# A change to a kernel

A Trainium2 kernel in raw Bass. Each change is traced through the code before it is run; then its result is given, and at the end why.

## The inputs

From the reference program:

~~~python
D_MODEL = 1024
BATCH = 1
SEQ = 1024
DEPTH = 1
CHUNK = 64
Q_BLOCK = 128
D_PLE = 256
D_MIX = D_MODEL
RET_WIDTH = D_MIX // 2
RET_HEADS = 4
RET_HEAD_DIM = RET_WIDTH // RET_HEADS
MLA_HEADS = 4
MLA_NOPE_DIM = 128
MLA_ROPE_DIM = 64
MLA_V_DIM = (D_MIX - RET_WIDTH) // MLA_HEADS
MLA_QK_DIM = MLA_NOPE_DIM + MLA_ROPE_DIM
Q_LORA = 256
KV_LORA = 128
D_FF = -(-8 * D_MODEL // (3 * 256)) * 256
ROPE_BASE = 10000.0
RMS_EPS = 1e-6
GN_EPS = 1e-5
IN_SIZES = (RET_WIDTH, RET_WIDTH, RET_WIDTH, RET_WIDTH, Q_LORA, KV_LORA, MLA_ROPE_DIM)
IN_COLS = sum(IN_SIZES)
IN_SPLITS = tuple(int(v) for v in np.cumsum(IN_SIZES)[:-1])
kernel_name = "hybrid_retention_mla_block"
_drawn_inputs = setup_inputs
def setup_inputs(seed: int = 0) -> dict:
    key = jax.random.key(seed)
    ks = jax.random.split(key, 20)
    f32 = jnp.float32
    def w(k, shape, fan_in):
        return jax.random.normal(k, shape, f32) * (fan_in ** -0.5)
    def gain(k, shape):
        return 1.0 + 0.02 * jax.random.normal(k, shape, f32)
    start = jax.random.randint(ks[2], (BATCH, 1), 0, 4096, dtype=jnp.int32)
    positions = (start + jnp.arange(SEQ, dtype=jnp.int32)[None, :]).astype(jnp.int32)
    return {
        "x": jax.random.normal(ks[0], (BATCH, SEQ, D_MODEL), f32),
        "p": jax.random.normal(ks[1], (DEPTH, BATCH, SEQ, D_PLE), f32),
        "positions": positions,
        "mix_norm_g": gain(ks[3], (DEPTH, D_MODEL)),
        "w_in": w(ks[4], (DEPTH, D_MODEL, IN_COLS), D_MODEL),
        "q_norm_g": gain(ks[5], (DEPTH, Q_LORA)),
        "w_uq": w(ks[6], (DEPTH, Q_LORA, MLA_HEADS * MLA_QK_DIM), Q_LORA),
        "kv_norm_g": gain(ks[7], (DEPTH, KV_LORA)),
        "w_ukv": w(ks[8], (DEPTH, KV_LORA, MLA_HEADS * (MLA_NOPE_DIM + MLA_V_DIM)), KV_LORA),
        "w_o": w(ks[9], (DEPTH, D_MIX, D_MODEL), D_MIX),
        "ffn_norm_g": gain(ks[10], (DEPTH, D_MODEL)),
        "w_ffn_gate": w(ks[11], (DEPTH, D_MODEL, D_FF), D_MODEL),
        "w_ffn_up": w(ks[12], (DEPTH, D_MODEL, D_FF), D_MODEL),
        "w_ffn_down": w(ks[13], (DEPTH, D_FF, D_MODEL), D_FF),
        "ple_norm_g": gain(ks[14], (DEPTH, D_MODEL)),
        "w_ple_gate": w(ks[15], (DEPTH, D_MODEL, D_MODEL), D_MODEL),
        "w_ple_proj": w(ks[16], (DEPTH, D_PLE, D_MODEL), D_PLE),
        "final_norm_g": gain(ks[17], (D_MODEL,)),
    }
def setup_inputs(seed=0):
    import zlib
    import numpy as np
    out = dict(_drawn_inputs(seed))
    spreads = {}
    factors = {'mix_norm_g': 3.549,
     'q_norm_g': 8.0,
     'kv_norm_g': 8.0,
     'ffn_norm_g': 4.538,
     'ple_norm_g': 8.0,
     'final_norm_g': 2.872}
    for name, (base, spread) in spreads.items():
        noise = np.random.default_rng([zlib.crc32(name.encode()), seed]).standard_normal(out[name].shape)
        drawn = base * np.exp(spread * noise) if base else spread * noise
        out[name] = __import__('jax').numpy.asarray(drawn.astype(out[name].dtype))
    for name, factor in factors.items():
        out[name] = (out[name] * factor).astype(out[name].dtype)
    return out
~~~

## The kernel

This version passes the check below. Parts that the changes do not touch are left out, as marked.

~~~python
from contextlib import ExitStack
import numpy as np
import concourse.bass as bass
from concourse import mybir
F32 = mybir.dt.float32
F32R = mybir.dt.float32r
I32 = mybir.dt.int32
ALU = mybir.AluOpType
ACT = mybir.ActivationFunctionType
AXX = mybir.AxisListType.X
P = 128
S = 1024
D = 1024
T = S // P
K = D // P
CHUNK = 64
HEADS = 4
HD = 128
ROPE = 64
QL, KVL = 256, 128
MLA_IN = QL + KVL + ROPE
QK = HD + ROPE
# ... lines 23 to 26 left out
HALF = 512
EPS, GN_EPS = 1e-6, 1e-5
SCALE = float(QK) ** -0.5
MASKED = -3.0e38
# ... lines 31 to 35 left out
C_IDENT, C_INV, C_DEC = 0, P, P + 64
# ... lines 37 to 49 left out
        seen = (i[:, None] // CHUNK) <= (i[None, :] // CHUNK)
# ... lines 51 to 56 left out
def build(nc, t_in, out):
    ctx = ExitStack()
    with ctx:
        def sb(name, shape, dt=F32):
            return ctx.enter_context(nc.sbuf_tensor(name, shape, dt))
        def sem(name):
            return ctx.enter_context(nc.semaphore(name))
        X = sb("X", [P, T * D])
        HTH = sb("HTH", [P, K, S], F32R)
        HTL = sb("HTL", [P, K, S], F32R)
        WF = sb("WF", [P, 20480], F32R)
        RAW = sb("RAW", [P, 4096])
        TMP = sb("TMP", [P, 4096])
        TAB = sb("TAB", [P, 2, T, 64])
        CST = sb("CST", [P, C_END])
# ... lines 72 to 78 left out
        ST = sb("ST", [P, 128])
        GK = sb("GK", [P, 3 * K])
        PS = ctx.enter_context(nc.psum_tensor("PS", [P, 8, HALF], F32))
        ident = CST[:, C_IDENT:C_IDENT + P]
# ... lines 83 to 86 left out
        CKV = X[:, T * HALF:2 * T * HALF].rearrange("p (t n) -> p t n", t=T)
        VALL = CKV
        QDEC = GB[:, HALF:2 * HALF]
        def tmp(a, n):
            return TMP[:, a:a + n]
        def bank(b, n=HALF):
            return PS[:, b, 0:n]
# ... lines 94 to 106 left out
        s_att = sem("s_att")
# ... lines 108 to 117 left out
        def big(slot, part, k, n=HALF):
# ... lines 119 to 126 left out
        def split_hi(e, m, dst, src, more=0):
            arrived(e, m, more * 4)
            nc.scalar.copy(dst, src).then_inc(w_hi, 1)
        def split_lo(e, m, dst, hi, src, more=0):
# ... lines 131 to 142 left out
        def mixed_hi(gains, g, c, src, n=HALF):
# ... lines 144 to 147 left out
        def mixed_lo(gains, g, c, src, n=HALF):
# ... lines 149 to 153 left out
        def product(dst, tile, slot, n=HALF, before=None):
# ... lines 155 to 204 left out
            def turned(t):
                if t >= 4:
                    e.wait_ge(s_e[t % 4], 16)
                if t >= 5:
                    e.wait_ge(n_mix.lo, 10 if t == 7 else 2 * (t - 5) + 2)
                e.dma_start(rows_turned(t), t_in["x_turned"][t]).then_inc(s_e[t % 4], 16)
# ... lines 211 to 309 left out
        def latent_squares(e, t):
# ... lines 311 to 317 left out
            nc.scalar.activation(SINK_KV, b[:, QL:QL + KVL], ACT.Square, scale=r,
                                 accum_out=ST[:, 17 + 2 * t:18 + 2 * t]).then_inc(ckv_out, 1)
# ... lines 320 to 421 left out
        r_scores, r_probs, r_okv = sem("r_scores"), sem("r_probs"), sem("r_okv")
# ... lines 423 to 427 left out
        gn_stats, gn_rstd, gn_rows, r_done = (sem("gn_stats"), sem("gn_rstd"),
                                                       sem("gn_rows"), sem("r_done"))
        NR = HEADS * T
# ... lines 431 to 439 left out
        B_T, B_S, B_KV = 0, 1, 3
# ... lines 441 to 458 left out
        def latents_turn(e, t):
            if t == 0:
                e.wait_ge(lat_rope, 5)
                e.wait_ge(lat_rows, 3 * T)
            else:
                e.wait_ge(lat_lo, t)
            for k in range(4):
                last = nc.tensor.transpose(PS[:, 7, k * P:k * P + P], CKV[:, t, k * P:k * P + P], ident)
            last.then_inc(lat_turned, 1)
        def latents_hi(e, t):
            if t == 0:
# ... lines 470 to 473 left out
        def latents_lo(e, t):
            e.wait_ge(lat_hi, t + 1)
            d = slice(t * P, t * P + P)
            nc.vector.tensor_tensor(CT[1][:, :, d], bank(7).rearrange("p (k n) -> p k n", k=4),
                                    CT[0][:, :, d].bitcast(F32), ALU.subtract).then_inc(lat_lo, 1)
        QUERY_BANK, VALUE_BANK = (4, 7) * 4, (5, 0) * 4
        TURN_BANK = (1, 2, 3, 6, 1, 6, 4, 7)
# ... lines 481 to 487 stand in the diff
            three(bank(QUERY_BANK[t], 256), [([CT[x][:, k, tok] for x in range(2)], [WR[y][:, k] for y in range(2)])
                                             for k in range(2)]).then_inc(b_q, 1)
        def latent_values(e, t):
            free, count = ((z_out, 2 * NR), (qk_out, NR))[t] if t < 2 else (b_v_out, t - 1)
            e.wait_ge(free, count)
            tok = slice(t * P, t * P + P)
            three(bank(VALUE_BANK[t]), [([CT[x][:, 2, tok] for x in range(2)], WV)]).then_inc(b_v, 1)
        def rotary_turn(e, t):
            free, count = ((r_probs, NR), (gn_rows, NR - 1), (r_state, states_before(NR)), (gn_rows, NR),
                           (b_qr, 1), (b_qr, 4), (b_ab, 14), (b_ab, 16))[t]
            e.wait_ge(b_qs, t + 1)
            e.wait_ge(free, count)
            for h in range(HEADS):
                last = nc.tensor.transpose(PS[:, TURN_BANK[t], h * P:h * P + P], QS[t % 2][:, h * P:h * P + P], ident)
            last.then_inc(b_turn, 1)
# ... lines 503 to 518 left out
        def rotary_high(e, t, engine):
            e.wait_ge(b_rot, 2 * t + 2)
            if t == 0:
                e.wait_ge(qd_out, NR)
            elif t == 1:
                e.wait_ge(r_probs, NR)
            else:
                e.wait_ge(b_turn, t - 1)
            high = QS[t % 2].rearrange("p (h n) -> p h n", h=HEADS)[:, :, 0:64].bitcast(F32R)
            engine(high, QRF[t % 2].rearrange("p (h n) -> p h n", h=HEADS)).then_inc(b_qh, 1)
        def rotary_low(e, t):
            e.wait_ge(b_qh, t + 1)
            qs = QS[t % 2].rearrange("p (h n) -> p h n", h=HEADS)
            nc.vector.tensor_tensor(qs[:, :, 64:128], QRF[t % 2].rearrange("p (h n) -> p h n", h=HEADS), qs[:, :, 0:64],
                                    ALU.subtract).then_inc(b_qs, 1)
        def value_rows(e, t):
            e.wait_ge(b_v, t + 1)
            nc.scalar.copy(VALL[:, t], bank(VALUE_BANK[t])).then_inc(b_v_out, 1)
        def rotary_rows(e, t):
            e.wait_ge(b_turn, t + 1)
            nc.scalar.copy(QRA[:, :, t * P:t * P + P],
                           bank(TURN_BANK[t]).rearrange("p (h n) -> p h n", h=HEADS)).then_inc(b_qr, 1)
        def pe_2(e):
            e.wait_ge(s_ident, 16)
            for s in range(NR + 3):
                if s < 5:
                    e.wait_ge(lat_rows, 3 * (1, 3, 4, 6, 7)[s])
                if s < NR:
                    if s % T == 0:
                        e.wait_ge(w_lo, M_RET + 4 * (s // T + 1))
                    if s >= 2:
                        e.wait_ge(z_out, 2 * (s - 1))
                    product(bank(4 + s % 2), s % T, s // T % 2).then_inc(z_proj, 1)
                elif s == NR:
# ... lines 553 to 555 left out
                if 0 <= u < NR:
                    e.wait_ge(rot, 3 * u + 2)
                    if u:
                        e.wait_ge(qk_out, u)
                    nc.tensor.transpose(PS[:, B_T, 0:P], Z(u)[:, 0:P], ident)
# ... lines 561 to 566 stand in the diff
                    if u:
                        e.wait_ge(r_probs, u)
                    nc.tensor.matmul(bank(B_S, P), QKT[u % 2][:, P:2 * P], QKT[u % 2][:, 0:P],
# ... lines 570 to 591 left out
                    latent_values(e, 1)
            rotary_turn(e, 0)
        def act_2(e):
            for s in range(NR + 1):
                if s < NR:
                    e.wait_ge(z_proj, s + 1)
                    if s >= 4:
                        e.wait_ge(r_done, s - 3)
                        e.wait_ge(r_okv, s - 3)
                    b = PS[:, 4 + s % 2]
                    r = rstd_of(0, s % T)
                    nc.scalar.activation(Z(s)[:, 0:3 * P], b[:, 0:3 * P], ACT.Copy, scale=r).then_inc(z_out, 1)
                    nc.scalar.activation(Z(s)[:, 3 * P:4 * P], b[:, 3 * P:4 * P], ACT.Silu, scale=r).then_inc(z_out, 1)
# ... lines 605 to 624 left out
        def pool_2(e):
            e.wait_ge(s_const, 16 * 4)
            for s in range(NR + 3):
# ... lines 628 to 642 left out
                if 0 <= u < NR:
# ... lines 644 to 652 left out
                    nc.gpsimd.tensor_tensor(RET[:, u % T, head * HD:(head + 1) * HD], ON[u % 2],
                                            Z(u)[:, 3 * P:4 * P], ALU.mult).then_inc(r_done, 1)
        def dve_2(e):
            e.wait_ge(s_sin, 2)
            e.wait_ge(s_const, 16 * 5)
            for s in range(NR + 3):
                if s < NR:
                    z = Z(s)[:, 0:2 * P].rearrange("p (g n) -> p g n", g=4)
                    ab = AB.rearrange("p (x g n) -> p x g n", x=2, g=4)
                    e.wait_ge(z_out, 2 * s + 2)
                    if s:
                        e.wait_ge(rot, 3 * s - 1)
                    for x, table in enumerate((COS, SIN)):
                        w = table[:, s % T].unsqueeze(1).to_broadcast([P, 4, 64])
                        nc.vector.tensor_tensor(ab[:, x], z, w, ALU.mult).then_inc(rot_ab, 1)
# ... lines 668 to 717 left out
        lat_turned, lat_hi, lat_lo = sem("lat_turned"), sem("lat_hi"), sem("lat_lo")
# ... lines 719 to 727 stand in the diff
        a_vh = sem("a_vh")
# ... lines 729 to 747 stand in the diff
                for n, (x, y) in enumerate(((0, 0), (0, 1), (1, 0))):
                    last = nc.tensor.matmul(dst, a[x], b[y], start=(i + n == 0), stop=(i == len(pairs) - 1 and n == 2))
# ... lines 750 to 760 stand in the diff
                    e.wait_ge(b_qs, T)
                else:
# ... lines 763 to 797 stand in the diff
                    rotary_high(e, t - 2, nc.scalar.copy)
                if t >= 4:
                    rotary_rows(e, t - 4)
# ... lines 801 to 809 stand in the diff
                rotary_low(e, t - 2)
# ... lines 811 to 819 stand in the diff
        def pe_3a(e):
# ... lines 821 to 1068 stand in the diff
                if t >= 4:
                    e.wait_ge(rt_lo, t - 3)
                for k in range(4):
                    last = nc.tensor.transpose(PS[:, (t + 2) % 4, k * P:k * P + P], RET[:, t, k * P:k * P + P], ident)
                last.then_inc(rt_turned, 1)
        def act_retention_hi(e, tiles):
            for t in tiles:
                e.wait_ge(rt_turned, t + 1)
                nc.scalar.copy(HTH[:, 0:4, t * P:t * P + P],
                               bank((t + 2) % 4).rearrange("p (k n) -> p k n", k=4)).then_inc(rt_hi, 1)
        def dve_retention_lo(e, tiles):
            for t in tiles:
                e.wait_ge(rt_hi, t + 1)
                d = slice(t * P, t * P + P)
                nc.vector.tensor_tensor(HTL[:, 0:4, d], bank((t + 2) % 4).rearrange("p (k n) -> p k n", k=4),
                                        HTH[:, 0:4, d].bitcast(F32), ALU.subtract).then_inc(rt_lo, 1)
# ... lines 1085 to 1124 left out
        def part(name, y):
# ... lines 1126 to 1151 left out
            return 1 if j % 2 else 5
# ... lines 1153 to 1161 stand in the diff
            sp_out_weights(e, 1, M_WO1, (2, 3))
            e.wait_ge(rt_turned, T)
            for t in range(4):
                e.dma_start(X3[:, t, :], t_in["x"][t * P:(t + 1) * P, :]).then_inc(s_x[t], 16)
            e.wait_ge(a_pv, NR)
            e.dma_start(GB[:, :], t_in["ffn_norm_g"].partition_broadcast(P)).then_inc(s_gain, 16)
# ... lines 1168 to 1178 left out
        def out_product(e, n):
            half, i = n // T, n % T
            t = ORD[i] if half else i
            e.wait_ge(rt_lo, t + 1)
            if n == 0:
                e.wait_ge(o_w_lo, HEADS)
                e.wait_ge(a_o_lo, NR - 1)
            if n == 1:
                e.wait_ge(a_pt, NR)
            if n == 3:
                e.wait_ge(a_o_lo, NR)
            if n >= 4:
                e.wait_ge(o_added, n - 2 if n in (8, 9) else n - 3)
            product(out_bank(n), t, 1 - half).then_inc(o_done, 1)
        def pe_4(e):
# ... lines 1194 to 1199 left out
            def first_block(q, which, ks, last_k):
                dst = two(bank(4 + 2 * q + which))
# ... lines 1202 to 1235 left out
        def ffn_squares(e, i):
# ... lines 1237 to 1240 left out
            nc.scalar.activation(HTH[:, :, t * P:t * P + P], X3[:, t, :].rearrange("p (k n) -> p k n", k=K), ACT.Square,
                                 accum_out=ST[:, 48 + i:49 + i]).then_inc(n_ffn.squares, 1)
# ... lines 1243 to 1854 left out
            def turn(t):
                if t in (4, 6):
                    ple_turn(e, t // 2 - 2)
# ... lines 1858 to 1897 left out
        LAST_SUM = ST[:, 84:85]
# ... lines 1899 to 1983 left out
        def act_6(e):
# ... lines 1985 to 2024 left out
            for i in range(2):
# ... lines 2026 to 2028 left out
                nc.scalar.activation(tmp(2048, n), X3[:, T - 1, HALF + i * n:HALF + i * n + n], ACT.Square, scale=D ** -0.5,
                                     accum_out=LAST_SUM if i else ST[:, 112 + T - 1:112 + T]).then_inc(n_out.squares, 1)
            e.wait_ge(n_out.rstd, 2 * T + 2)
            e.wait_ge(g_last, 2)
            nc.scalar.activation(raw(T - 1)[:, HALF:D], raw(T - 1)[:, HALF:D], ACT.Copy,
                                 scale=rstd_of(96, T - 1)).then_inc(g_last, 1)
            e.wait_ge(g_last, 3)
            e.dma_start(out[(T - 1) * P:T * P, HALF:D], raw(T - 1)[:, HALF:D]).then_inc(s_out[3], 16)
        def squares_half(e, half, t):
# ... lines 2038 to 2042 left out
            nc.scalar.activation(tmp(2048, HALF), X3[:, t, half * HALF:(half + 1) * HALF], ACT.Square, scale=D ** -0.5,
                                 accum_out=ST[:, 96 + 16 * half + t:97 + 16 * half + t]).then_inc(n_out.squares, 1)
# ... lines 2045 to 2126 left out
        def pe_6(e):
            for u in range(2 * T):
                half, t = u // T, u % T
                tok = slice(t * P, t * P + P)
# ... lines 2131 to 2207 left out
def kernel(x, p, positions, mix_norm_g, w_in, q_norm_g, w_uq, kv_norm_g, w_ukv, w_o,
# ... lines 2209 to 2213 left out
    arrays = {
        "x": np.asarray(x)[0],
# ... lines 2216 to 2222 stand in the diff
        "q_norm_g": np.asarray(q_norm_g)[0],
        "kv_norm_g": np.asarray(kv_norm_g)[0], "ffn_norm_g": np.asarray(ffn_norm_g)[0],
        "final_norm_g": np.asarray(final_norm_g),
# ... lines 2226 to 2230 left out
    maps, t_in = {}, {}
    for name, a in arrays.items():
        a = np.ascontiguousarray(a)
        maps["in_" + name] = a
        t_in[name] = nc.dram_tensor("in_" + name, a.shape, mybir.dt.from_np(a.dtype), kind="ExternalInput").ap()
# ... lines 2236 to 2239 left out
~~~

## The check

Each version is built for the chip and then run in the instruction-level simulator with its race detector on. The run must end, and the outputs must be finite and agree with the reference within bounds. A version can fail by a data race, a semaphore race, a deadlock, NaN or inf, wrong values, a read of memory that it has not written, or a refusal by the build. The simulator fills memory that was never written with NaN and refuses most reads of bytes that still belong to an earlier tile.

## Change 1, to the kernel above

~~~diff
--- before.py
+++ after.py
@@ -481,7 +481,7 @@
         def latent_queries(e, t):
             free, count = ((z_out, 2 * NR - 2), (lat_lo, T))[t] if t < 2 else (b_ab, 2 * t - 2)
             if t == 0:
-                e.wait_ge(b_w_lo, 3)
+                e.wait_ge(b_w_lo, 2)
             e.wait_ge(lat_lo, t + 1)
             e.wait_ge(free, count)
             tok = slice(t * P, t * P + P)
@@ -561,6 +561,8 @@
                     nc.tensor.transpose(PS[:, B_T, P:2 * P], Z(u)[:, P:2 * P], ident).then_inc(qk_turned, 1)
                 if NR - T <= s < NR:
                     latents_turn(e, s - NR + T)
+                    if 3 <= s - NR + T <= 6:
+                        query_weights(e, s - NR + T - 3)
                 u = s - 2
                 if 0 <= u < NR:
                     e.wait_ge(qk_out, u + 1)
@@ -719,9 +721,9 @@
         b_w, b_w_lo, b_v, b_v_out = sem("b_w"), sem("b_w_lo"), sem("b_v"), sem("b_v_out")
         b_q, b_ab, b_rot, b_qs, b_turn, b_qr = (sem("b_q"), sem("b_ab"), sem("b_rot"), sem("b_qs"),
                                                 sem("b_turn"), sem("b_qr"))
-        a_w, a_w_lo = sem("a_w"), sem("a_w_lo")
+        q_w, a_w, a_w_lo = sem("q_w"), sem("a_w"), sem("a_w_lo")
         b_qh, o_w_hi, o_w_lo = sem("b_qh"), sem("o_w_hi"), sem("o_w_lo")
-        a_proj, a_hi, a_lo, a_qr = sem("a_proj"), sem("a_hi"), sem("a_lo"), sem("a_qr")
+        a_proj, a_hi, a_lo = sem("a_proj"), sem("a_hi"), sem("a_lo")
         a_scores, a_mask, a_max, a_bias = sem("a_scores"), sem("a_mask"), sem("a_max"), sem("a_bias")
         a_exp, a_rec, a_prob, a_turn = sem("a_exp"), sem("a_rec"), sem("a_prob"), sem("a_turn")
         a_pt, a_pv, a_o_hi, a_o_lo = sem("a_pt"), sem("a_pv"), sem("a_o_hi"), sem("a_o_lo")
@@ -729,19 +731,21 @@
         rt_turned, rt_hi, rt_lo = sem("rt_turned"), sem("rt_hi"), sem("rt_lo")
         CT = [WF[:, 0:4096].rearrange("p (k n) -> p k n", k=4), WF[:, 4096:8192].rearrange("p (k n) -> p k n", k=4)]
         WS = 16384
-        WQ = [WF[:, WS + p * 384:WS + p * 384 + 256].rearrange("p (k n) -> p k n", k=2) for p in range(2)]
-        WK = [WF[:, WS + p * 384 + 256:WS + p * 384 + 384] for p in range(2)]
-        QR = WF[:, WS + 768:WS + 1792]
-        WR = [WF[:, WS + 1792 + p * 1024:WS + 2304 + p * 1024].rearrange("p (k n) -> p k n", k=2) for p in range(2)]
-        WV = [WF[:, WS + 2304 + p * 1024:WS + 2816 + p * 1024] for p in range(2)]
+        WQ = [WF[:, WS + p * 1024:WS + p * 1024 + 1024].rearrange("p (h k n) -> p h k n", h=HEADS, k=2) for p in range(2)]
+        WR = [WF[:, WS + 2048 + p * 1024:WS + 2560 + p * 1024].rearrange("p (k n) -> p k n", k=2) for p in range(2)]
+        WV = [WF[:, WS + 2560 + p * 1024:WS + 3072 + p * 1024] for p in range(2)]
         QRA = HTH[:, 0:4]
-        KT = [HTL[:, 0], HTL[:, 1]]
-        QT = [HTL[:, 2], HTL[:, 3]]
+        QT = [[HTL[:, 0], HTL[:, 1]], [HTL[:, 2], HTL[:, 3]]]
+        KT = [CT[0][:, 2], CT[1][:, 2]]
+        KR = [CT[0][:, 3], CT[1][:, 3]]
         QA, QB, QRF = ([RAW[:, a:a + 256], RAW[:, a + 256:a + 512]] for a in (2560, 3072, 3584))
         QS = [QDEC, CST[:, C_DEC:C_DEC + HALF]]
         PT = [tmp(2048, 1024), tmp(3072, 1024)]
         VH = GB[:, :].rearrange("p (t n) -> p t n", t=T)
-        RAWQ = RAW[:, 0:1536].rearrange("p (k n) -> p k n", k=2)
+        RAWU = RAW[:, 0:1024].rearrange("p (h k n) -> p h k n", h=HEADS, k=2)
+        RAWK = RAW[:, 1024:1536].rearrange("p (h n) -> p h n", h=HEADS)
+        RAWR = RAW[:, 1536:2048].rearrange("p (k n) -> p k n", k=2)
+        RAWV = RAW[:, 2048:2560]
         RAWO = RAW[:, 2560:3584]
         def three(dst, pairs):
             for i, (a, b) in enumerate(pairs):
@@ -750,11 +754,10 @@
             return last
         def sp_3(e):
             e.wait_ge(w_lo, M_WO1)
-            for k in range(2):
-                e.dma_start(RAWQ[:, k], t_in["w_uq"][k * P:(k + 1) * P, :]).then_inc(s_att, 16)
-            for k in range(2):
-                e.dma_start(RAW[:, 1536 + k * 512:2048 + k * 512],
-                            t_in["w_ukv"][:, k * 512:(k + 1) * 512]).then_inc(s_att, 16)
+            e.dma_start(RAWR, t_in["w_uq_rotary"].rearrange("(k p) n -> p k n", p=P)).then_inc(s_att, 16)
+            e.dma_start(RAWV, t_in["w_ukv_values"]).then_inc(s_att, 16)
+            e.dma_start(RAW[:, 0:1024], t_in["w_uq_turned"]).then_inc(s_att, 16)
+            e.dma_start(RAW[:, 1024:1536], t_in["w_ukv_turned"]).then_inc(s_att, 16)
             w = t_in["w_o"].rearrange("(k p) n -> p k n", p=P)
             for c in range(4):
                 if c == 0:
@@ -763,35 +766,35 @@
                     e.wait_ge(o_w_lo, c)
                 for k in range(2):
                     e.dma_start(RAWO[:, k * HALF:(k + 1) * HALF], w[:, 2 * c + k, 0:HALF]).then_inc(s_att, 16)
-        def all_heads(width, a, n):
-            if width == QK:
-                return RAWQ.rearrange("p k (h n) -> p k h n", h=HEADS)[:, :, :, a:a + n]
-            return RAW[:, 1536:2560].rearrange("p (h n) -> p h n", h=HEADS)[:, :, a:a + n]
+        W_QK_BANK = PS[:, B_S, P:3 * P].rearrange("p (k n) -> p k n", k=2)
+        def query_weights(e, h):
+            if h == 0:
+                e.wait_ge(s_att, 64)
+            else:
+                e.wait_ge(a_w_lo, h)
+            for k in range(2):
+                last = nc.tensor.matmul(W_QK_BANK[:, k], RAWU[:, h, k], RAWK[:, h], start=True, stop=True)
+            last.then_inc(q_w, 1)
         def latent_weights_hi(e, t):
             if t == 2:
                 e.wait_ge(s_att, 64)
-                for k in range(2):
-                    nc.scalar.copy(WR[0][:, k].rearrange("p (h n) -> p h n", h=HEADS),
-                                   all_heads(QK, HD, ROPE)[:, k]).then_inc(b_w, 1)
+                nc.scalar.copy(WR[0], RAWR).then_inc(b_w, 1)
+            if 3 <= t <= 6:
+                e.wait_ge(q_w, t - 2)
+                nc.scalar.copy(WQ[0][:, t - 3], W_QK_BANK).then_inc(a_w, 1)
             if t == 4:
-                nc.scalar.copy(WV[0].rearrange("p (h n) -> p h n", h=HEADS), all_heads(2 * HD, HD, HD)).then_inc(b_w, 1)
-            if t == 6:
-                head_w_hi(e, 0)
+                nc.scalar.copy(WV[0], RAWV).then_inc(b_w, 1)
         def latent_weights_lo(e, t):
             if t == 2:
-                for k in range(2):
-                    e.wait_ge(b_w, k + 1)
-                    nc.vector.tensor_tensor(WR[1][:, k].rearrange("p (h n) -> p h n", h=HEADS),
-                                            all_heads(QK, HD, ROPE)[:, k],
-                                            WR[0][:, k].rearrange("p (h n) -> p h n", h=HEADS).bitcast(F32),
-                                            ALU.subtract).then_inc(b_w_lo, 1)
+                e.wait_ge(b_w, 1)
+                nc.vector.tensor_tensor(WR[1], RAWR, WR[0].bitcast(F32), ALU.subtract).then_inc(b_w_lo, 1)
+            if 3 <= t <= 6:
+                e.wait_ge(a_w, t - 2)
+                nc.vector.tensor_tensor(WQ[1][:, t - 3], W_QK_BANK, WQ[0][:, t - 3].bitcast(F32),
+                                        ALU.subtract).then_inc(a_w_lo, 1)
             if t == 4:
-                e.wait_ge(b_w, 3)
-                nc.vector.tensor_tensor(WV[1].rearrange("p (h n) -> p h n", h=HEADS), all_heads(2 * HD, HD, HD),
-                                        WV[0].rearrange("p (h n) -> p h n", h=HEADS).bitcast(F32),
-                                        ALU.subtract).then_inc(b_w_lo, 1)
-            if t == 6:
-                head_w_lo(e, 0)
+                e.wait_ge(b_w, 2)
+                nc.vector.tensor_tensor(WV[1], RAWV, WV[0].bitcast(F32), ALU.subtract).then_inc(b_w_lo, 1)
         def act_3a(e):
             for t in range(2, T):
                 if t < T - 1:
@@ -801,9 +804,13 @@
                 if t == T - 1:
                     nc.scalar.activation(ST[:, 120:121], PIH[:, 0:1], ACT.Exp).then_inc(s_warm, 1)
                 value_rows(e, t)
+                if t == T - 1:
+                    queries_hi(e, 0, 0)
             rotary_rows(e, T - 4)
             rotary_rows(e, T - 3)
-            head_hi(e, 0, 0, lambda: rotary_rows(e, T - 2))
+            queries_hi(e, 0, 1)
+            rotary_rows(e, T - 2)
+            rotary_rows(e, T - 1)
         def dve_3a(e):
             for t in range(4, T - 1):
                 rotary_products(e, t)
@@ -811,9 +818,12 @@
             rotary_high(e, T - 3, nc.vector.tensor_copy)
             rotary_low(e, T - 3)
             rotary_products(e, T - 1)
-            for t in (T - 2, T - 1):
-                rotary_high(e, t, nc.vector.tensor_copy)
-                rotary_low(e, t)
+            queries_lo(e, 0, 0)
+            rotary_high(e, T - 2, nc.vector.tensor_copy)
+            rotary_low(e, T - 2)
+            queries_lo(e, 0, 1)
+            rotary_high(e, T - 1, nc.vector.tensor_copy)
+            rotary_low(e, T - 1)
         def pool_3a(e):
             for t in range(4, T):
                 rotary_sums(e, t)
@@ -821,248 +831,216 @@
             for t in range(4, T):
                 latent_queries(e, t)
                 latent_values(e, t)
+                if t == T - 1:
+                    e.wait_ge(b_qr, 2)
+                    head_queries(e, 0, 0)
                 rotary_turn(e, t - 3)
             rotary_turn(e, T - 3)
-            e.wait_ge(b_qr, 2)
-            head_queries(e, 0, 0)
+            e.wait_ge(b_qr, 3)
+            head_queries(e, 0, 1)
             rotary_turn(e, T - 2)
-        def head_w_hi(e, h):
-            nc.scalar.copy(WQ[0], RAWQ[:, :, bass.ds(h * QK, HD)]).then_inc(a_w, 1)
-            nc.scalar.copy(WK[0], RAW[:, bass.ds(h * 2 * HD + 1536, HD)]).then_inc(a_w, 1)
-        def head_w_lo(e, h):
-            e.wait_ge(a_w, h * 2 + 2)
-            nc.vector.tensor_tensor(WQ[1], RAWQ[:, :, bass.ds(h * QK, HD)], WQ[0].bitcast(F32),
-                                    ALU.subtract).then_inc(a_w_lo, 1)
-            nc.vector.tensor_tensor(WK[1], RAW[:, bass.ds(h * 2 * HD + 1536, HD)], WK[0].bitcast(F32),
-                                    ALU.subtract).then_inc(a_w_lo, 1)
+            rotary_turn(e, T - 1)
+        def query_bank(h, b):
+            return bank(5 if h else 2 + b)
         def head_queries(e, h, b):
-            if b == 0:
-                e.wait_ge(a_w_lo, h * 2 + 2)
+            if h == 0:
+                e.wait_ge(a_w_lo, HEADS)
+            elif b == 0:
+                e.wait_ge(a_pt, (h - 1) * T)
+                if h >= 2:
+                    e.wait_ge(a_scores, (h - 1) * T)
+            else:
+                e.wait_ge(a_lo, h * 2 + 1)
             blk = slice(b * HALF, (b + 1) * HALF)
-            three(bank(2 + b), [([WQ[x][:, k] for x in range(2)], [CT[y][:, k, blk] for y in range(2)])
-                                for k in range(2)]).then_inc(a_proj, 1)
-        def head_keys(e, h, blocks=(0, 1)):
-            for b in blocks:
-                blk = slice(b * HALF, (b + 1) * HALF)
-                three(bank(b), [(WK, [CT[y][:, 2, blk] for y in range(2)])]).then_inc(a_proj, 1)
-        FIRST_PLACES = ((QT, 2), (KT, 0), (QT, 3), (KT, 1))
-        PLACES = ((QT, 2), (QT, 3), (KT, 0), (KT, 1))
-        def head_hi(e, h, part, amid=None):
-            for n in (2 * part, 2 * part + 1):
-                where, b = (FIRST_PLACES if amid else PLACES)[n]
-                e.wait_ge(a_proj, h * 4 + n + 1)
-                blk = slice((b % 2) * HALF, (b % 2 + 1) * HALF)
-                nc.scalar.copy(where[0][:, blk], bank(b)).then_inc(a_hi, 1)
-                if amid and n == 0:
-                    amid()
-                if n == (1 if amid else 2):
-                    nc.scalar.copy(QR[:, 0:2 * P], rotary(h, slice(0, 2 * P))).then_inc(a_qr, 1)
-                if amid and n == 2:
-                    amid()
-            if part == 1:
-                if amid:
-                    e.wait_ge(b_qr, T)
-                nc.scalar.copy(QR[:, 2 * P:S], rotary(h, slice(2 * P, S))).then_inc(a_qr, 1)
-        def rotary(h, tok):
-            return HTH[:, bass.ds(h, 1), tok].rearrange("p a n -> p (a n)")
-        def head_lo(e, h, places=PLACES):
-            for n, (where, b) in enumerate(places):
-                e.wait_ge(a_hi, h * 4 + n + 1)
-                blk = slice((b % 2) * HALF, (b % 2 + 1) * HALF)
-                nc.vector.tensor_tensor(where[1][:, blk], bank(b), where[0][:, blk].bitcast(F32),
-                                        ALU.subtract).then_inc(a_lo, 1)
+            three(query_bank(h, b), [([WQ[x][:, h, k] for x in range(2)], [CT[y][:, k, blk] for y in range(2)])
+                                     for k in range(2)]).then_inc(a_proj, 1)
+        def queries_hi(e, h, b):
+            e.wait_ge(a_proj, h * 2 + b + 1)
+            blk = slice(b * HALF, (b + 1) * HALF)
+            nc.scalar.copy(QT[h % 2][0][:, blk], query_bank(h, b)).then_inc(a_hi, 1)
+        def queries_lo(e, h, b):
+            e.wait_ge(a_hi, h * 2 + b + 1)
+            blk = slice(b * HALF, (b + 1) * HALF)
+            nc.vector.tensor_tensor(QT[h % 2][1][:, blk], query_bank(h, b), QT[h % 2][0][:, blk].bitcast(F32),
+                                    ALU.subtract).then_inc(a_lo, 1)
         def seen(t):
             return (1, (t + 1) * P) if t < 4 else (2, (t + 1) * P // 2)
-        SCORE_BANK = (2, 0, 3, 1, 2, 0, 2, 0)
+        SCORE_BANK = (2, 3, 0, 1, 2, 0, 2, 0)
         def score_banks(t):
             nb, n = seen(t)
             return PS[:, SCORE_BANK[t]:SCORE_BANK[t] + nb, 0:n]
-        def pe_head(e, h, early, after):
-            def scores(t):
-                if t in (0, 3):
-                    e.wait_ge(a_lo, h * 4 + (4 if t else 3))
-                if t in (0, 2):
-                    e.wait_ge(a_qr, h * 2 + (2 if t else 1))
-                if t >= 4:
-                    e.wait_ge(a_exp, h * T + t - 1)
-                tok = slice(t * P, t * P + P)
-                nb, n = seen(t)
-                for c in range(nb):
-                    blk = slice(c * n, c * n + max(n, 2 * P))
-                    dst = bank(SCORE_BANK[t] + c, max(n, 2 * P))
-                    for i, (a, b) in enumerate(((QT[0], KT[0]), (QT[0], KT[1]), (QT[1], KT[0]),
-                                                (QR, CT[0][:, 3]), (QR, CT[1][:, 3]))):
-                        last = nc.tensor.matmul(dst, a[:, tok], b[:, blk], start=(i == 0), stop=(i == 4))
-                last.then_inc(a_scores, 1)
-            def turn(t):
-                e.wait_ge(a_prob, h * T + t + 1)
-                e.wait_ge(a_pt, h * T + t)
-                for j in range(t + 1):
-                    last = nc.tensor.transpose(PS[:, 4 + j // 4, (j % 4) * P:(j % 4) * P + P],
-                                               tmp((t % 2) * 1024 + j * P, P), ident)
-                last.then_inc(a_turn, 1)
-            def values(t):
-                e.wait_ge(a_vh, h * 2 + (1 if t < 2 else 2))
-                e.wait_ge(a_pt, h * T + t + 1)
-                e.wait_ge(a_o_lo, h * T + max(0, t - 1))
-                for j in range(t + 1):
-                    last = nc.tensor.matmul(bank(6 + t % 2, P), VH[:, j], PT[t % 2][:, j * P:j * P + P], start=(j == 0), stop=(j == t))
-                last.then_inc(a_pv, 1)
-            for t in range(3):
-                scores(t)
-            for t in range(T):
-                if t == 0:
-                    scores(3)
-                elif 2 <= t < T - 2:
-                    scores(t + 2)
-                elif t >= T - 2:
-                    e.wait_ge(a_exp, h * T + T - 1)
-                    early(t + 2 - T)
-                if t >= 1:
-                    values(t - 1)
-                turn(t)
-            e.wait_ge(a_exp, h * T + T)
-            after(lambda: values(T - 1))
+        def value_part(h, j):
+            return VH[:, j] if h == HEADS - 1 else VALL[:, j, h * HD:(h + 1) * HD]
+        def pe_scores(e, n):
+            h, t = n // T, n % T
+            if h == 0:
+                e.wait_ge(b_qr, (1, 2, 3, 5, 5, 6, 7, 8)[t])
+            if n == 2:
+                e.wait_ge(b_v_out, T)
+            if t == 0 or t == 4 or n == 1:
+                e.wait_ge(a_lo, h * 2 + (1 if t == 0 else 2))
+            if n >= 4:
+                e.wait_ge(a_exp, n - 2 if t in (2, 3, 4) else n - 1 if t != 1 else n - 2)
+            tok = slice(t * P, t * P + P)
+            q_h, q_l = QT[h % 2]
+            nb, width = seen(t)
+            for c in range(nb):
+                blk = slice(c * width, c * width + max(width, 2 * P))
+                dst = bank(SCORE_BANK[t] + c, max(width, 2 * P))
+                for i, (a, b) in enumerate(((q_h, KT[0]), (q_h, KT[1]), (q_l, KT[0]), (QRA[:, h], KR[0]), (QRA[:, h], KR[1]))):
+                    last = nc.tensor.matmul(dst, a[:, tok], b[:, blk], start=(i == 0), stop=(i == 4))
+            last.then_inc(a_scores, 1)
+        def pe_turn(e, n):
+            t = n % T
+            e.wait_ge(a_prob, n + 1)
+            e.wait_ge(a_pt, n)
+            if n == 0:
+                e.wait_ge(b_qr, 7)
+            for j in range(t + 1):
+                last = nc.tensor.transpose(PS[:, 4 + j // 4, (j % 4) * P:(j % 4) * P + P], tmp((t % 2) * 1024 + j * P, P), ident)
+            last.then_inc(a_turn, 1)
+        def pe_values(e, n):
+            h, t = n // T, n % T
+            if n == (HEADS - 1) * T:
+                e.wait_ge(a_vh, 1)
+            if n < 2:
+                e.wait_ge(b_qr, 7 + n)
+            e.wait_ge(a_pt, n + 1)
+            if n >= 2:
+                e.wait_ge(a_o_lo, n - 1)
+            for j in range(t + 1):
+                last = nc.tensor.matmul(bank(6 + t % 2, P), value_part(h, j), PT[t % 2][:, j * P:j * P + P], start=(j == 0),
+                                        stop=(j == t))
+            last.then_inc(a_pv, 1)
+        AHEAD = ((3,), (4,), (), (5,), (6,), (7,), (8, 9), (10,))
+        def pe_3b(e):
+            for n in range(3):
+                pe_scores(e, n)
+            for n in range(NR):
+                h, t = n // T, n % T
+                for m in AHEAD[t]:
+                    if h * T + m < NR:
+                        pe_scores(e, h * T + m)
+                if t in (0, 2) and h + 1 < HEADS:
+                    head_queries(e, h + 1, t // 2)
+                if h == HEADS - 1 and t >= T - 2:
+                    if t == T - 2:
+                        e.wait_ge(r_done, NR)
+                    e.wait_ge(a_exp, NR + t + 1 - T)
+                    pe_retention_turn(e, (2 * t + 4 - 2 * T, 2 * t + 5 - 2 * T))
+                if n >= 1:
+                    pe_values(e, n - 1)
+                pe_turn(e, n)
+            e.wait_ge(a_exp, NR)
+            out_product(e, 0)
+            pe_values(e, NR - 1)
+            pe_retention_turn(e, (4, 5))
+            out_product(e, 1)
+            pe_retention_turn(e, (6, 7))
         def out_weights_hi(e, h, i):
             e.wait_ge(s_att, h * 32 + 96)
-            nc.scalar.copy(WF[:, bass.ds(h * 1024 + 8192 + i * HALF, HALF)], RAWO[:, i * HALF:(i + 1) * HALF]).then_inc(o_w_hi, 1)
+            a = h * 1024 + 8192 + i * HALF
+            nc.scalar.copy(WF[:, a:a + HALF], RAWO[:, i * HALF:(i + 1) * HALF]).then_inc(o_w_hi, 1)
         def out_weights_lo(e, h):
             e.wait_ge(o_w_hi, h * 2 + 2)
-            nc.gpsimd.tensor_tensor(WF[:, bass.ds(h * 1024 + 12288, 1024)], RAWO,
-                                    WF[:, bass.ds(h * 1024 + 8192, 1024)].bitcast(F32), ALU.subtract).then_inc(o_w_lo, 1)
-        def act_head(e, h, early, late, after, turned=None):
-            def exp(t):
-                e.wait_ge(a_bias, h * T + t + 1)
-                e.wait_ge(a_turn, h * T + max(0, t - 1))
-                nb, n = seen(t)
-                dst = tmp((t % 2) * 1024, nb * n).rearrange("p (b n) -> p b n", b=nb)
-                nc.scalar.activation(dst, score_banks(t), ACT.Exp, bias=ST[:, 76 + t % 2:77 + t % 2],
-                                     scale=SCALE, accum_out=ST[:, 78 + t % 2:79 + t % 2]).then_inc(a_exp, 1)
-            def out_hi(t):
-                e.wait_ge(a_pv, h * T + t + 1)
-                nc.scalar.copy(HTH[:, bass.ds(h + 4, 1), t * P:t * P + P],
-                               bank(6 + t % 2, P).unsqueeze(1)).then_inc(a_o_hi, 1)
-            exp(0)
-            for t in range(T):
-                if t + 1 < T:
-                    exp(t + 1)
-                if turned and t == T - 1:
-                    turned(1)
-                if t >= 1:
-                    out_hi(t - 1)
-                if turned and t == T - 2:
-                    turned(0)
-                if t == 3:
-                    early()
+            a = h * 1024 + 8192
+            nc.gpsimd.tensor_tensor(WF[:, a + 4096:a + 5120], RAWO, WF[:, a:a + 1024].bitcast(F32),
+                                    ALU.subtract).then_inc(o_w_lo, 1)
+        def act_exp(e, n):
+            t = n % T
+            e.wait_ge(a_bias, n + 1)
+            if n >= 2:
+                e.wait_ge(a_turn, n - 1)
+            nb, width = seen(t)
+            dst = tmp((t % 2) * 1024, nb * width).rearrange("p (b n) -> p b n", b=nb)
+            nc.scalar.activation(dst, score_banks(t), ACT.Exp, bias=ST[:, 76 + t % 2:77 + t % 2],
+                                 scale=SCALE, accum_out=ST[:, 78 + t % 2:79 + t % 2]).then_inc(a_exp, 1)
+        def act_out_hi(e, n):
+            h, t = n // T, n % T
+            e.wait_ge(a_pv, n + 1)
+            nc.scalar.copy(HTH[:, h + 4, t * P:t * P + P], bank(6 + t % 2, P)).then_inc(a_o_hi, 1)
+        def act_3b(e):
+            e.wait_ge(r_done, NR)
+            act_exp(e, 0)
+            for n in range(NR):
+                h, t = n // T, n % T
+                last_head = h == HEADS - 1
+                if n + 1 < NR:
+                    act_exp(e, n + 1)
+                if t in (0, 2) and not last_head:
+                    queries_hi(e, h + 1, t // 2)
+                if last_head and t == T - 1:
+                    act_retention_hi(e, [1])
+                if n >= 1:
+                    act_out_hi(e, n - 1)
+                if last_head and t == T - 2:
+                    act_retention_hi(e, [0])
                 if t in (4, 5):
                     out_weights_hi(e, h, t - 4)
-                if t == T - 1:
-                    late()
-                e.wait_ge(a_turn, h * T + t + 1)
-                e.wait_ge(a_pv, h * T + max(0, t - 1))
-                n = (t + 1) * P
-                src = PS[:, 4:6, :].rearrange("p b n -> p (b n)")[:, 0:n]
-                nc.scalar.copy(PT[t % 2][:, 0:n], src).then_inc(a_pt, 1)
-            after()
-            out_hi(T - 1)
-        def dve_head(e, h, early, after, turned=None):
-            def biggest(t):
-                e.wait_ge(a_scores, h * T + t + 1)
-                e.wait_ge(a_exp, h * T + max(0, t - 1))
-                src = score_banks(t)
-                nb, n = seen(t)
-                nc.vector.memset(src[0:CHUNK, nb - 1, n - CHUNK:n], MASKED).then_inc(a_mask, 1)
-                e.wait_ge(a_mask, h * T + t + 1)
-                nc.vector.tensor_reduce(ST[:, 74 + t % 2:75 + t % 2], src, mybir.AxisListType.XY if nb > 1 else AXX,
-                                        ALU.max).then_inc(a_max, 1)
-                e.wait_ge(a_max, h * T + t + 1)
-                nc.vector.tensor_scalar(ST[:, 76 + t % 2:77 + t % 2], ST[:, 74 + t % 2:75 + t % 2], -SCALE, None,
-                                        ALU.mult).then_inc(a_bias, 1)
-            def out_lo(t):
-                e.wait_ge(a_o_hi, h * T + t + 1)
-                d = slice(t * P, t * P + P)
-                nc.vector.tensor_tensor(HTL[:, bass.ds(h + 4, 1), d], bank(6 + t % 2, P).unsqueeze(1),
-                                        HTH[:, bass.ds(h + 4, 1), d].bitcast(F32), ALU.subtract).then_inc(a_o_lo, 1)
-            def divide(t):
-                e.wait_ge(a_exp, h * T + t + 1)
-                n = (t + 1) * P
-                nc.vector.reciprocal(ST[:, 80 + t % 2:81 + t % 2], ST[:, 78 + t % 2:79 + t % 2]).then_inc(a_rec, 1)
-                e.wait_ge(a_rec, h * T + t + 1)
-                p = tmp((t % 2) * 1024, n)
-                nc.vector.tensor_scalar(p, p, ST[:, 80 + t % 2:81 + t % 2], None, ALU.mult).then_inc(a_prob, 1)
-            biggest(0)
-            biggest(1)
-            divide(0)
-            for t in range(T):
-                if t + 2 < T:
-                    biggest(t + 2)
-                if t + 1 < T:
-                    divide(t + 1)
-                if turned and t == T - 1:
-                    turned(1)
-                if t >= 1:
-                    out_lo(t - 1)
-                if turned and t == T - 2:
-                    turned(0)
-                if t == 3:
-                    early()
-            after()
-            out_lo(T - 1)
-        def pe_3b(e):
-            e.wait_ge(b_v_out, T)
-            head_keys(e, 0, [0])
-            e.wait_ge(b_qr, 3)
-            head_queries(e, 0, 1)
-            rotary_turn(e, T - 1)
-            e.wait_ge(b_qr, 5)
-            head_keys(e, 0, [1])
-            def next_keys(values, h):
-                head_keys(e, h)
-                values()
-            with e.Fori(0, HEADS - 1) as h:
-                pe_head(e, h, lambda b: head_queries(e, h + 1, b), lambda values: next_keys(values, h + 1))
-            e.wait_ge(r_done, NR)
-            def first_turns(b):
-                if b:
-                    e.wait_ge(a_exp, NR)
-                pe_retention_turn(e, (2 * b, 2 * b + 1))
-            def out_products(values):
-                out_product(e, 0)
-                values()
-                pe_retention_turn(e, (4, 5))
-                out_product(e, 1)
-                pe_retention_turn(e, (6, 7))
-            pe_head(e, HEADS - 1, first_turns, out_products)
-        def nothing():
-            pass
-        def act_3b(e):
-            e.wait_ge(r_done, NR)
-            head_hi(e, 0, 1, lambda: rotary_rows(e, T - 1))
-            def next_weights(h):
-                e.wait_ge(a_proj, h * 4 + 4)
-                head_w_hi(e, h + 1)
-            def next_queries(h):
-                e.wait_ge(a_scores, h * T + T)
-                head_hi(e, h + 1, 0)
-            with e.Fori(0, HEADS - 1) as h:
-                act_head(e, h, lambda: next_weights(h), lambda: next_queries(h), lambda: head_hi(e, h + 1, 1))
-            act_head(e, HEADS - 1, nothing, nothing, lambda: act_retention_hi(e, (2, 3)),
-                     lambda i: act_retention_hi(e, [i]))
+                e.wait_ge(a_turn, n + 1)
+                if n >= 2:
+                    e.wait_ge(a_pv, n - 1)
+                width = (t + 1) * P
+                src = PS[:, 4:6, :].rearrange("p b n -> p (b n)")[:, 0:width]
+                nc.scalar.copy(PT[t % 2][:, 0:width], src).then_inc(a_pt, 1)
+            act_retention_hi(e, (2, 3))
+            act_out_hi(e, NR - 1)
             act_retention_hi(e, range(4, T))
+        def dve_biggest(e, n):
+            t = n % T
+            e.wait_ge(a_scores, n + 1)
+            if n >= 2:
+                e.wait_ge(a_exp, n - 1)
+            src = score_banks(t)
+            nb, width = seen(t)
+            nc.vector.memset(src[0:CHUNK, nb - 1, width - CHUNK:width], MASKED).then_inc(a_mask, 1)
+            e.wait_ge(a_mask, n + 1)
+            nc.vector.tensor_reduce(ST[:, 74 + t % 2:75 + t % 2], src, mybir.AxisListType.XY if nb > 1 else AXX,
+                                    ALU.max).then_inc(a_max, 1)
+            e.wait_ge(a_max, n + 1)
+            nc.vector.tensor_scalar(ST[:, 76 + t % 2:77 + t % 2], ST[:, 74 + t % 2:75 + t % 2], -SCALE, None,
+                                    ALU.mult).then_inc(a_bias, 1)
+        def dve_out_lo(e, n):
+            h, t = n // T, n % T
+            e.wait_ge(a_o_hi, n + 1)
+            d = slice(t * P, t * P + P)
+            nc.vector.tensor_tensor(HTL[:, h + 4, d], bank(6 + t % 2, P), HTH[:, h + 4, d].bitcast(F32),
+                                    ALU.subtract).then_inc(a_o_lo, 1)
+        def dve_divide(e, n):
+            t = n % T
+            e.wait_ge(a_exp, n + 1)
+            nc.vector.reciprocal(ST[:, 80 + t % 2:81 + t % 2], ST[:, 78 + t % 2:79 + t % 2]).then_inc(a_rec, 1)
+            e.wait_ge(a_rec, n + 1)
+            p = tmp((t % 2) * 1024, (t + 1) * P)
+            nc.vector.tensor_scalar(p, p, ST[:, 80 + t % 2:81 + t % 2], None, ALU.mult).then_inc(a_prob, 1)
         def dve_3b(e):
-            head_lo(e, 0, FIRST_PLACES)
-            with e.Fori(0, HEADS - 1) as h:
-                dve_head(e, h, lambda: head_w_lo(e, h + 1), lambda: head_lo(e, h + 1))
-            dve_head(e, HEADS - 1, nothing, lambda: dve_retention_lo(e, (2, 3)), lambda i: dve_retention_lo(e, [i]))
+            dve_biggest(e, 0)
+            dve_biggest(e, 1)
+            dve_divide(e, 0)
+            for n in range(NR):
+                h, t = n // T, n % T
+                last_head = h == HEADS - 1
+                if n + 2 < NR:
+                    dve_biggest(e, n + 2)
+                if n + 1 < NR:
+                    dve_divide(e, n + 1)
+                if t in (0, 2) and not last_head:
+                    queries_lo(e, h + 1, t // 2)
+                if last_head and t == T - 1:
+                    dve_retention_lo(e, [1])
+                if n >= 1:
+                    dve_out_lo(e, n - 1)
+                if last_head and t == T - 2:
+                    dve_retention_lo(e, [0])
+            dve_retention_lo(e, (2, 3))
+            dve_out_lo(e, NR - 1)
             dve_retention_lo(e, range(4, T))
         def pool_3b(e):
             e.wait_ge(b_v_out, T)
             e.wait_ge(b_turn, T)
             e.wait_ge(r_okv, NR)
-            with e.Fori(0, HEADS) as h:
-                e.wait_ge(a_pv, h * T)
-                for a, b in ((0, 2), (2, T)):
-                    nc.gpsimd.tensor_copy(VH[:, a:b], VALL[:, a:b, bass.ds(h * HD, HD)]).then_inc(a_vh, 1)
+            nc.gpsimd.tensor_copy(VH, VALL[:, :, (HEADS - 1) * HD:HEADS * HD]).then_inc(a_vh, 1)
+            for h in range(HEADS):
                 out_weights_lo(e, h)
         def pe_retention_turn(e, tiles):
             for t in tiles:
@@ -1153,9 +1131,11 @@
         def bank_a(j):
             return 7 if j % 2 else 6
         def sp_4(e):
-            e.wait_ge(a_w_lo, 2 * HEADS)
+            e.wait_ge(q_w, HEADS)
+            e.wait_ge(b_w_lo, 2)
             sp_out_weights(e, 1, M_WO1, (0, 1))
-            e.wait_ge(a_vh, 2 * HEADS)
+            e.wait_ge(a_vh, 1)
+            e.wait_ge(a_pv, (HEADS - 1) * T)
             for t in range(4, T):
                 e.dma_start(X3[:, t, :], t_in["x"][t * P:(t + 1) * P, :]).then_inc(s_x[t % 4], 16)
             e.wait_ge(o_w_lo, HEADS)
@@ -2216,7 +2196,11 @@
         "x_turned": np.asarray(x)[0].reshape(T, P, K, P).transpose(0, 3, 2, 1),
         "p_turned": np.asarray(p)[0, 0].T,
         "positions": np.asarray(positions).reshape(T, P).T,
-        "w_in": np.asarray(w_in)[0], "w_uq": np.asarray(w_uq)[0], "w_ukv": np.asarray(w_ukv)[0],
+        "w_in": np.asarray(w_in)[0],
+        "w_uq_rotary": np.asarray(w_uq)[0].reshape(QL, HEADS, QK)[:, :, HD:].reshape(QL, HEADS * ROPE),
+        "w_uq_turned": np.asarray(w_uq)[0].reshape(QL, HEADS, QK)[:, :, :HD].transpose(2, 1, 0).reshape(HD, HEADS * QL),
+        "w_ukv_turned": np.asarray(w_ukv)[0].reshape(KVL, HEADS, 2 * HD)[:, :, :HD].transpose(2, 1, 0).reshape(HD, HEADS * KVL),
+        "w_ukv_values": np.asarray(w_ukv)[0].reshape(KVL, HEADS, 2 * HD)[:, :, HD:].reshape(KVL, HEADS * HD),
         "w_o": np.asarray(w_o)[0], "w_ffn_gate": np.asarray(w_ffn_gate)[0],
         "w_ffn_up": np.asarray(w_ffn_up)[0], "w_ffn_down": np.asarray(w_ffn_down)[0],
         "w_ple_gate": np.asarray(w_ple_gate)[0], "w_ple_proj": np.asarray(w_ple_proj)[0],
~~~

### Trace

1. Hunks in order.
- `latent_queries`: the `b_w_lo` wait goes from 3 to 2.
- `pe_2`: adds `query_weights` for t 3..6.
- Semaphores: `q_w` is new and `a_qr` is gone.
- Views: `WQ` holds all heads. `WR` and `WV` move by 256 columns. `QT` becomes two slots in HTL 0..3. `KT` and `KR` alias `CT` rows 2 and 3. RAW is recut.
- `sp_3`: four new loads.
- `latent_weights_hi/lo`: counts change, and bank 1 is read.
- Phases 3a and 3b: query blocks are interleaved, Fori loops are unrolled, keys are dropped, and `VH` is used for head 3 only.
- `sp_4`: new waits. Host arrays: rearranged weights.

2. Host layouts. `w_uq_turned` is [HD, h·QL], and `RAWU` reads it as (h k n), with k·n = 256. The matmul of `RAWU[:, h, k]` and `RAWK[:, h]` contracts HD and gives [QL part, KVL]. `three(query_bank...)` then gives [KVL, tokens]. Scores against `CT[..][:, 2]`, the normalized KV latent, equal the old q·k product. All operands have 128 partitions. The product is the same apart from rounding.

3. Columns of WF. `WQ` takes 0..2048 past WS. `WR` takes 2048..2560 and 3072..3584. `WV` takes 2560..3072 and 3584..4096, ending at 20480. These are disjoint and in bounds. The old use of the last 256 columns stands in left-out lines. RAW pieces end at 2560, where `QA` begins.

4. Weight counts. `b_w` is 1 at t=2 and 2 at t=4, and `b_w_lo` is 1 then 2. `latent_queries` at t=0 waits for 2. `s_att` 64 is the full total of four loads, so no partial DMA count can satisfy it. `out_weights_hi` wants 96 + 32h, which is 64 plus two loads per chunk.

5. `query_weights` h runs at s=27..30. h=1 waits `a_w_lo` 1, which needs `a_w` 1, then `q_w` 1 from s=27. The chain points backwards. The exact places of the callers in `act_2` and `dve_2` are left out.

6. Does `W_QK_BANK` meet other users of bank 1? It is columns 128..383, and retention scores use `bank(B_S, P)`, columns 0..127. No bytes overlap. After `query_weights(e, 0)` at s=27, PE issues scores for u=25, waiting only on `qk_out` 26 and `r_probs` 25. Neither depends on `a_w` 1. So ACT can read columns 128..383 while PE writes columns 0..127. The Trainium skill's page on PSUM says a bank × quadrant collision counts even at disjoint columns. On the chip this is a hazard. Whether the race detector judges by bank or by byte is not printed. It stays open.

7. Does either group clear the other's sum? Both weight matmuls use `start=True, stop=True`, and each finishes alone. Cleared bits leave data intact, so values hold. `rotary_turn(e, 0)` later overwrites all 512 columns of bank 1. It waits `b_qs` 1 and `r_probs` NR; the DVE place of these relative to `a_w_lo` 4 is left out.

8. First query blocks. Block 0 writes bank 2 after `b_qr` 2, which is turn 1's reader. Block 1 writes bank 3 after `b_qr` 3. DVE runs `queries_lo(0,0)`, then high 6, which waits `b_turn` 5. PE issues turn 4 after query block 0. High 7 waits `b_turn` 6; turn 5 precedes query block 1. There is no cycle.

9. Score banks, with `SCORE_BANK` (2,3,0,1,2,0,2,0). n=0 waits `a_lo` 1 and n=1 waits `a_lo` 2, freeing banks 2 and 3. n=2 on bank 0 waits `b_v_out` 8. n=3 on bank 1 waits `b_qr` 5, turn 4's reader. n=4 on banks 2,3 waits `a_exp` 2. n=5 on 0,1 waits 4; n=6 waits 5; n=7 waits 6. n=8 waits 7, so exp 6 has left bank 2. n=9 waits 7 for bank 3. n=10 waits 8 for bank 0, n=11 waits 9, n=12 waits 10, n=13 waits 12. Each covers the former owner.

10. Progress. At PE iteration 3, scores 5 needs exp 3, which needs `a_turn` 2, already issued. Iteration 6 has scores 8 needing exp 6 and `a_turn` 5, issued at iteration 4. Iteration 9 has scores 12 needing exp 9 and `a_turn` 8, issued at 7. DVE `dve_biggest(n + 2)` asks for scores 4, 5, 6 at iterations 2, 3, 4; PE issued them at 1, 3, 4. At the end, `a_exp` 32 needs turn 29, issued before iteration 31.

11. Later queries use bank 5. Block 0 waits `a_pt` (h-1)·8, so the old transposes have been copied. Block 1 waits `a_lo` 2h+1. Transposes reach bank 5 again at t=4, behind `a_prob`, which DVE issues after `queries_lo(…, 1)` on its strict FIFO. QT slots: h≥2 waits `a_scores` (h-1)·8, the last reader of that slot.

12. TMP, PT and ST slots. Exp n waits `a_turn` n-1; the PT copy waits `a_pv` n-1; values n wait `a_o_lo` n-1; `dve_biggest` waits `a_exp` n-1. Each names the use two steps earlier.

13. Retention turns overwrite HTH/HTL 0..3, where head 3's queries lie. Scores 31 are issued at iteration 29, before the turns at 30, and `rt_turned` follows in matmul program order. Tiles 0,1 use banks 2,3 after `a_exp` 31. Tiles 2,3 use banks 0,1 after `a_exp` 32.

14. `VH` over GB waits `b_turn` 8 and `r_okv`. Heads 0..2 read `VALL` directly, and X3 loads over it wait `a_vh` 1 and `a_pv` 24. Loads over RAW wait `q_w` 4 and `b_w_lo` 2, covering all four raw pieces. Both overwrites have their readers behind them.

15. Weighing. No byte overlap, lost count or cycle appears in the printed lines. The riskiest new access is `W_QK_BANK` sharing bank 1 with retention scores; its bytes are separated by `PS[:, B_S, P:3 * P]`, but no line orders the engines. A bank-level detector would report a data race there first. The rest of the rewrite is accounted for slot by slot, so the forecast leans narrowly to a pass, with a bank conflict as the main alternative.

Verdict before the run: it passes the check (chance of passing: 60 in 100).

### Result

The version failed with a data race.

~~~text
PsumBankConflict: PSUM bank conflict (core 0): Activation READ(PS) and the earlier PE WRITE(PS) both use PSUM bank 1, partitions 0-31, and nothing orders them: the earlier instruction is PE instruction #1046 and engine Activation is only synchronized with PE instructions through #1045.
Prior Instruction I-7887 :  PE Matmult wait:S[r_probs]>=25 out=[dt.float32@PS_set+512:[[4096, 128], [1, 128]]] in=[dt.float32@TMP_set+3328:[[4096, 128], [1, 128]], dt.float32@TMP_set+3456:[[4096, 128], [1, 128]]] start_tensor_calc=True stop_tensor_calc=True tile_size=(128, 128) tile_position=(0, 0)  update:S[r_scores]++1
Current Instruction I-2222 : ACT TensorCopy wait:S[q_w]>=1 out=[dt.float32r@WF_set+16384:[[20480, 128], [1, 256]]] in=[dt.float32@PS_set+640:[[4096, 128], [1, 256]]]  update:S[a_w]++1
~~~

## Trying a fix

Step 6 found this: I-7887, the u=25 score matmul, writes PSUM bank 1 as PE #1046, while ACT's I-2222 reads `W_QK_BANK` knowing PE only through #1045. Weight products need bank 1 exclusively; phase 3a offers that between rotary turns 0 and 4, with every caller printed.

~~~diff
--- before.py
+++ after.py
@@ -562,6 +562,4 @@
                 if NR - T <= s < NR:
                     latents_turn(e, s - NR + T)
-                    if 3 <= s - NR + T <= 6:
-                        query_weights(e, s - NR + T - 3)
                 u = s - 2
                 if 0 <= u < NR:
@@ -767,20 +765,29 @@
                 for k in range(2):
                     e.dma_start(RAWO[:, k * HALF:(k + 1) * HALF], w[:, 2 * c + k, 0:HALF]).then_inc(s_att, 16)
-        W_QK_BANK = PS[:, B_S, P:3 * P].rearrange("p (k n) -> p k n", k=2)
-        def query_weights(e, h):
-            if h == 0:
+        W_QK_BANK = bank(B_S)
+        def query_weights(e, i):
+            if i == 0:
                 e.wait_ge(s_att, 64)
+                e.wait_ge(b_qr, 1)
             else:
-                e.wait_ge(a_w_lo, h)
-            for k in range(2):
-                last = nc.tensor.matmul(W_QK_BANK[:, k], RAWU[:, h, k], RAWK[:, h], start=True, stop=True)
+                e.wait_ge(a_w_lo, i)
+            for j in range(4):
+                h, k = 2 * i + j // 2, j % 2
+                last = nc.tensor.matmul(PS[:, B_S, j * P:j * P + P], RAWU[:, h, k], RAWK[:, h], start=True, stop=True)
             last.then_inc(q_w, 1)
+        def query_weights_part(i, part):
+            a = WS + part * 1024 + i * HALF
+            return WF[:, a:a + HALF]
+        def query_weights_hi(e, i):
+            e.wait_ge(q_w, i + 1)
+            nc.scalar.copy(query_weights_part(i, 0), W_QK_BANK).then_inc(a_w, 1)
+        def query_weights_lo(e, i):
+            e.wait_ge(a_w, i + 1)
+            nc.vector.tensor_tensor(query_weights_part(i, 1), W_QK_BANK, query_weights_part(i, 0).bitcast(F32),
+                                    ALU.subtract).then_inc(a_w_lo, 1)
         def latent_weights_hi(e, t):
             if t == 2:
                 e.wait_ge(s_att, 64)
                 nc.scalar.copy(WR[0], RAWR).then_inc(b_w, 1)
-            if 3 <= t <= 6:
-                e.wait_ge(q_w, t - 2)
-                nc.scalar.copy(WQ[0][:, t - 3], W_QK_BANK).then_inc(a_w, 1)
             if t == 4:
                 nc.scalar.copy(WV[0], RAWV).then_inc(b_w, 1)
@@ -789,8 +796,4 @@
                 e.wait_ge(b_w, 1)
                 nc.vector.tensor_tensor(WR[1], RAWR, WR[0].bitcast(F32), ALU.subtract).then_inc(b_w_lo, 1)
-            if 3 <= t <= 6:
-                e.wait_ge(a_w, t - 2)
-                nc.vector.tensor_tensor(WQ[1][:, t - 3], W_QK_BANK, WQ[0][:, t - 3].bitcast(F32),
-                                        ALU.subtract).then_inc(a_w_lo, 1)
             if t == 4:
                 e.wait_ge(b_w, 2)
@@ -805,4 +808,6 @@
                     nc.scalar.activation(ST[:, 120:121], PIH[:, 0:1], ACT.Exp).then_inc(s_warm, 1)
                 value_rows(e, t)
+                if t in (5, 6):
+                    query_weights_hi(e, t - 5)
                 if t == T - 1:
                     queries_hi(e, 0, 0)
@@ -816,4 +821,6 @@
                 rotary_products(e, t)
                 rotary_low(e, t - 2)
+                if t in (5, 6):
+                    query_weights_lo(e, t - 5)
             rotary_high(e, T - 3, nc.vector.tensor_copy)
             rotary_low(e, T - 3)
@@ -832,4 +839,6 @@
                 latent_queries(e, t)
                 latent_values(e, t)
+                if t in (5, 6):
+                    query_weights(e, t - 5)
                 if t == T - 1:
                     e.wait_ge(b_qr, 2)
@@ -845,5 +854,5 @@
         def head_queries(e, h, b):
             if h == 0:
-                e.wait_ge(a_w_lo, HEADS)
+                e.wait_ge(a_w_lo, 2)
             elif b == 0:
                 e.wait_ge(a_pt, (h - 1) * T)
@@ -1132,5 +1141,5 @@
             return 7 if j % 2 else 6
         def sp_4(e):
-            e.wait_ge(q_w, HEADS)
+            e.wait_ge(q_w, 2)
             e.wait_ge(b_w_lo, 2)
             sp_out_weights(e, 1, M_WO1, (0, 1))
~~~

`b_qr` 1 releases bank 1 from turn 0. Two heads fill it; ACT reads after `q_w`, DVE after `a_w`, and PE reuses it after `a_w_lo`, so no two engines overlap. Turn 4 follows `head_queries`, which waits for both pairs. The waits point backwards through iterations 5 and 6, and both counts become 2. The remaining risk is another fault of the large rewrite, hidden until now, particularly in phase 3b or left-out lines. Chance of passing: 70 in 100.

The patched version passed the check.

The run confirms that the reordered program passes the check; it was not run on a chip. The patch cures the fault with real order, and gives up doing the weight products during `pe_2`. "Weight products need bank 1 exclusively" is too strong: any bank whose users are ordered would serve. Score matmuls waiting for `a_w` would order the reported pair. Each weight product would also have to come after the read of the scores before it: `query_weights(e, 0)` stands ahead of the wait for `r_probs` 25, and the lines that might order it otherwise are left out. No run tested each hunk alone.

## Why change 1 failed

The deciding rule, in the message and in the Trainium skill's PSUM page, is bank × quadrant, not bytes. A chip is exposed too: when the accesses overlap in time it raises `PSUM_COLLISION`, even at disjoint columns, and colliding reads mostly return wrong data. The kernel before change 1 had no such product to read: it copied head weights from SBUF, out of `RAWQ` and `RAW`.

The trace in hindsight. Step 6 had the pair, then left it open with "Whether the race detector judges by bank or by byte is not printed". That sentence is true of the printed check, which names "a data race" without saying how one is judged. But the skill's rule that the same step cited is by bank × quadrant, so the unordered pair was already a fault on the chip and should have weighed against a pass.

Step 15 went wrong by giving weight to `PS[:, B_S, P:3 * P]` separating the bytes, which does not answer a bank rule, and by forecasting a pass although it admitted that "no line orders the engines". Step 7 tested only accumulation bits and the later `rotary_turn`.

The recounts of the `a_exp` waits, `AHEAD` order and `s_att` totals in steps 4, 9, 10 and 13 hold against the printed code. The trace named no second fault, and the patched version, which keeps phase 3b's score, turn and value order, met none.

To carry over. When a change puts a new matmul result into spare columns of a PSUM bank that is still in use, check that each access to that bank × quadrant is ordered with every access there by another engine: the new write with earlier readers, and the new reads with later writes and with other engines' reads. Disjoint columns do not replace that order.
